# A change to a kernel

A Trainium2 kernel in Tile. Each change is traced through the code before it is run; then its result is given, and at the end why.

## The inputs

From the reference program:

~~~python
D_MODEL = 1024
BATCH = 1
SEQ = 512
DEPTH = 2
GRID_W = 64
CTX_LEN = 256
N_MIXERS = 3
Q_BLOCK = 128
ROPE_BASE = 10000.0
NORM_EPS = 1e-6
DIFF_DH = 64
DIFF_HEADS = D_MODEL // (2 * DIFF_DH)
GQA_DH = 128
GQA_HEADS = D_MODEL // GQA_DH
GQA_KV_HEADS = max(GQA_HEADS // 4, 1)
GQA_GROUP = GQA_HEADS // GQA_KV_HEADS
GLA_HEADS = 4
GLA_DK = D_MODEL // 2
GLA_DV = D_MODEL
GLA_DK_H = GLA_DK // GLA_HEADS
GLA_DV_H = GLA_DV // GLA_HEADS
GLA_GATE_RANK = 16
GLA_TAU = 16.0
GLA_CHUNK = 64
FFN_HIDDEN = ((8 * D_MODEL // 3 + 255) // 256) * 256
N_A = len(range(0, DEPTH, N_MIXERS))
N_B = len(range(1, DEPTH, N_MIXERS))
N_C = len(range(2, DEPTH, N_MIXERS))
kernel_name = 'hybrid_diff_gqa_gla_prefix_dit'
~~~

The reference program's inputs, by name, type and shape:

~~~text
x: float32 [1, 512, 1024]
c: float32 [1, 1024]
ctx: float32 [1, 256, 1024]
c_ctx: float32 [1024]
ada_w: float32 [2, 1024, 6144]
ada_b: float32 [2, 6144]
norm1_g: float32 [2, 1024]
norm2_g: float32 [2, 1024]
ffn_w_gu: float32 [2, 1024, 5632]
ffn_w_down: float32 [2, 2816, 1024]
diff_w_in: float32 [1, 1024, 3072]
diff_w_out: float32 [1, 1024, 1024]
diff_q_norm: float32 [1, 64]
diff_k_norm: float32 [1, 64]
diff_lambda_q1: float32 [1, 64]
diff_lambda_k1: float32 [1, 64]
diff_lambda_q2: float32 [1, 64]
diff_lambda_k2: float32 [1, 64]
diff_subln: float32 [1, 128]
gqa_w_in: float32 [1, 1024, 1536]
gqa_w_out: float32 [1, 1024, 1024]
gqa_q_norm: float32 [1, 128]
gqa_k_norm: float32 [1, 128]
gla_w_in: float32 [0, 1024, 3072]
gla_gate_w1_fwd: float32 [0, 1024, 16]
gla_gate_w2_fwd: float32 [0, 16, 512]
gla_gate_b_fwd: float32 [0, 512]
gla_gate_w1_bwd: float32 [0, 1024, 16]
gla_gate_w2_bwd: float32 [0, 16, 512]
gla_gate_b_bwd: float32 [0, 512]
gla_out_norm: float32 [0, 256]
gla_w_out: float32 [0, 1024, 1024]
~~~

## The kernel

This version passes the check below. Parts that the changes do not touch are left out, as marked.

~~~python
import math
from contextlib import ExitStack, nullcontext
import concourse.bass as bass
import concourse.tile as tile
from concourse import mybir
from concourse.masks import make_identity
from concourse._compat import with_exitstack
F32 = mybir.dt.float32
F32R = mybir.dt.float32r
I32 = mybir.dt.int32
AF = mybir.ActivationFunctionType
ALU = mybir.AluOpType
AX = mybir.AxisListType
PSUM = bass.MemoryType.PSUM
P = 128
D = 1024
KC = D // P
SEQ = 512
CTX = 256
T = SEQ + CTX
NLAT = SEQ // P
NTB = T // P
HID = 2816
NHC = HID // P
# ... lines 25 to 29 left out
DIFF_DH = 64
DIFF_HEADS = D // (2 * DIFF_DH)
GQA_DH = 128
GQA_HEADS = D // GQA_DH
GQA_KV = max(GQA_HEADS // 4, 1)
GQA_GROUP = GQA_HEADS // GQA_KV
# ... lines 36 to 44 left out
):
    nc = tc.nc
    V, S, G, PE = nc.vector, nc.scalar, nc.gpsimd, nc.tensor
    def dma(dst, src, pin=False):
        d = nc.sync.dma_start(dst, src)
        if pin:
            tc.keep_in_program_order(d)
    const = ctx.enter_context(tc.tile_pool(name="const", bufs=1))
    rawp = ctx.enter_context(tc.tile_pool(name="rawp", bufs=3))
    small = ctx.enter_context(tc.tile_pool(name="small", bufs=3))
    adap = ctx.enter_context(tc.tile_pool(name="adap", bufs=2))
    psum = {
        name: ctx.enter_context(tc.tile_pool(name=f"ps{name}", bufs=2, space=PSUM, reuse_waits="tile"))
        for name in "SPT"
    }
    def raw_tile(name, k, n):
        t = rawp.tile([P, 2048], F32, tag="raw", name=name)
        return t[:, : k * n].rearrange("p (k n) -> p k n", k=k)
    def ps2(name):
        return psum["S"].tile([P, 2, 512], F32, tag="psS", name=name)
    def psb(name, pool="P"):
        return psum[pool].tile([P, 512], F32, tag=f"ps{pool}", name=name)
    pools = {}
    def slab(tag, dt, name, k=1):
        pool, bufs = pools[tag]
        t = pool.tile([P, 2048], dt, tag=tag, name=name, bufs=bufs)
        return t if k == 1 else t.rearrange("p (k n) -> p k n", k=k)
# ... lines 72 to 83 left out
    def mm3(ps, lhi, llo, rhi, rlo, start, stop):
        PE.matmul(ps, lhi, rhi, start=start, stop=False)
        PE.matmul(ps, lhi, rlo, start=False, stop=False)
        PE.matmul(ps, llo, rhi, start=False, stop=stop)
# ... lines 88 to 90 left out
        V.scalar_tensor_tensor(r, m, 1.5, r, op0=ALU.add, op1=ALU.mult)
    def rstd_start(ss, n, width, name):
        m = small.tile([P, width], F32, tag=f"m{width}", name=f"m_{name}")
        r = small.tile([P, width], F32, tag=f"r{width}", name=f"r_{name}")
        V.tensor_scalar(m, ss, 1.0 / n, EPS, op0=ALU.mult, op1=ALU.add)
        S.activation(r, m, AF.Ln)
        S.activation(r, r, AF.Exp, scale=-0.5)
# ... lines 98 to 102 left out
    def x_src(tb):
        return x_in[0, tb * P : (tb + 1) * P, :] if tb < NLAT else ctx_in[0, (tb - NLAT) * P : (tb - NLAT + 1) * P, :]
    class Part:
        def __init__(self, tiles, c0=0, n=None):
            self.tiles, self.cols, self.per = tiles, slice(c0, None if n is None else c0 + n), KC // len(tiles)
        def k(self, k, cols=None):
            return self.tiles[k // self.per][:, k % self.per, cols or self.cols]
        def q(self, q):
            k0 = 4 * q % self.per
            return self.tiles[4 * q // self.per][:, k0 : k0 + 4, self.cols]
    class Act:
        def __init__(self, pfx, lat, cx=None):
            self.t = {}
            self.t[0] = [Part([slab(t, F32R, f"{pfx}lat{h}{q}", 4) for q, t in enumerate(ts)]) for h, ts in zip("hl", lat)]
            if cx:
                self.t[1] = [Part([slab(t, F32R, f"{pfx}ctx{h}", KC)]) for h, t in zip("hl", cx)]
# ... lines 119 to 128 stand in the diff
    ap_e = ape_es.enter_context(tc.tile_pool(name="ape", bufs=1, reuse_waits="tile"))
    ap_v = ape_es.enter_context(tc.tile_pool(name="apv", bufs=1, reuse_waits="tile"))
    es = ExitStack()
    npool = es.enter_context(tc.tile_pool(name="np0", bufs=2, reuse_waits="tile"))
    tb_order = [4, 5, 0, 1, 2, 3]
    xt0 = {tb: npool.tile([P, D], F32, tag="xt", name=f"xt{tb}") for tb in tb_order[:2]}
    R_C, R_CC, R_SUB = 0, 8, 16
    rows_c = npool.tile([P, P], F32, tag="rowsc", name="rows_c", bufs=1)
    dma(rows_c[0:8, :], c_in.rearrange("o (k p) -> (o k) p", p=P))
    dma(rows_c[8:16, :], cctx_in.rearrange("(k p) -> k p", p=P))
    dma(rows_c[16:17, :], subln)
    for tb in tb_order[:2]:
        dma(xt0[tb], x_src(tb))
# ... lines 142 to 151 left out
    ps = psb("ps_rowsc", "T")
# ... lines 153 to 155 left out
    cond = const.tile([P, KC, 32], F32, name="cond")
# ... lines 157 to 167 left out
    def gate_load(which):
        g = slab("gate", F32, f"gate0{which}", 2)
        for s in range(2):
            dma(g[:, s, :], grow0[which, s].partition_broadcast(P))
        gates[0, which] = g
    def ada_gate(j):
        ev = ada_mm(0, j, "P")
        row = adap.tile([P, 512], F32, tag="adaev", name=f"adarow0_{j}")
        dma(row[0:2, :], ada_b[0, j * 512 : j * 512 + 512].partition_broadcast(2))
        ps = psb(f"ps_adag0_{j}")
# ... lines 178 to 180 left out
    def ada_steps(l, j, cs, pool, tag, accs):
        accs += [pool.tile([P, 512], F32, tag=tag, name=f"adacc{l}_{j}_{s}") for s in cs]
        for half in range(2):
# ... lines 184 to 193 left out
    def ada_acc(*args):
        accs = []
        for _ in ada_steps(*args, accs):
            pass
        return accs
    def ada_cols(l, j, accs):
        n = len(accs)
        ps = psb(f"ps_adac{l}_{j}")
        for i in range(4):
            for x, acc in enumerate(accs):
                PE.matmul(ps[:, i * n + x : i * n + x + 1], acc[:, i * P : (i + 1) * P], ones_m[:, 0:1], start=True, stop=True)
        b0 = R_B + l * 48 + 4 * j
        V.scalar_tensor_tensor(
            mod[l][:, 4 * j : 4 * j + 4, :n], ps[:, : 4 * n].rearrange("p (i s) -> p i s", i=4), float(P),
            cols[:, b0 : b0 + 4].unsqueeze(2).to_broadcast([P, 4, n]), op0=ALU.mult, op1=ALU.add)
        if j in (3, 9):
            ada_scale(l, j // 6, ns=n)
    def ada_row(l, j, dst, acc):
        row = adap.tile([P, 512], F32, tag="adaev", name=f"adarow{l}_{j}")
        dma(row[0:1, :], ada_b[l : l + 1, j * 512 : j * 512 + 512])
        ps = psb(f"ps_adar{l}_{j}")
        PE.matmul(ps[0:1, :], ones_m[:, 0:1], acc, start=True, stop=True)
        V.scalar_tensor_tensor(row[0:1, :], ps[0:1, :], float(P), row[0:1, :], op0=ALU.mult, op1=ALU.add)
        dma(dst, row[0:1, :])
    def ada_mm(l, j, bank, wp=()):
        ps = psb(f"ps_ada{l}_{j}", bank)
        for half in range(2):
            if half in wp:
                w = npool.tile([P, 4, 512], F32, tag="aw", name=f"adaw{l}_{j}_{half}", bufs=4)
# ... lines 223 to 230 left out
        ev = adap.tile([P, 512], F32, tag="adaev", name=f"adaev{l}_{j}")
        (S.copy if bank == "P" else V.tensor_copy)(ev, ps)
        return ev
    def ada_chunk(l, j, ev=None, bank="P", wp=()):
        if ev is None:
            ev = ada_mm(l, j, bank, wp)
# ... lines 237 to 243 left out
    def ada_scale(l, which, k0=0, nk=KC, ns=2):
# ... lines 245 to 253 left out
        S.activation(xs, xt, AF.Square, accum_out=ss)
        r = rstd_act(ss, D, 1, f"n{nm}")
        V.tensor_scalar(xs, xt, r, None, op0=ALU.mult)
        return xs
    def norm_t(xs, tb, l, which, banks=None):
# ... lines 259 to 264 left out
                pt = psb(nm, "T") if q or l + which == 2 else ps2(nm)[:, 0, :]
# ... lines 266 to 269 left out
    last_v, last_s, last_m = [None], [None], [None]
    def norm_mod(xs, src, tb, l, which, nv=4):
# ... lines 272 to 284 left out
    def norm_m(xs, src, tb, l, which, hi, lo, nv=4):
# ... lines 286 to 290 left out
    def norm_b(xs, tb, l, which, hi, lo, banks=None):
        norm_m(xs, norm_t(xs, tb, l, which, banks), tb, l, which, hi, lo)
    class Forms:
        def __init__(self, l, halves, tiles):
            self.l, self.halves, self.tiles, self.ht, self.late = l, halves, tiles, {}, []
        def put(self, name, j, src, eng):
            if name not in self.tiles:
                self.late.append((name, j, src, eng))
                return
            t, cs = self.tiles[name], slice(j * P, j * P + P)
            S.copy(t[:, 0, :, cs], src)
            last_v[0] = eng.tensor_sub(t[:, 1, :, cs], src, t[:, 0, :, cs])
        def rest(self, tiles):
            self.tiles.update(tiles)
            for a in sorted(self.late, key=lambda a: a[0]):
                self.put(*a)
        def done(self, xs, tb, banks=None):
            ht = norm_mod(xs, norm_t(xs, tb, self.l, 1, banks), tb, self.l, 1)
            half = 0 if tb in self.halves[0] else 1
            j = self.halves[half].index(tb)
            lo, hi = ht[:, 0:4, :], ht[:, 4:8, :]
            self.ht[half, j] = (lo, hi)
            if half == 0:
                self.put("b11", j, lo, V)
                self.put("b21", j, hi, G)
            else:
                b11, b21 = self.ht[0, j]
                self.put("b22", j, hi, G)
                V.tensor_sub(b11, lo, b11)
                self.put("t1", j, b11, V)
                V.tensor_sub(lo, hi, lo)
                V.tensor_sub(hi, hi, b11)
                self.put("t2", j, hi, G)
                V.tensor_sub(b21, b21, hi)
                self.put("t3", j, lo, V)
                self.put("t4", j, b21, G)
# ... lines 327 to 334 left out
    def o_acc(wt, act, ch, tb, ks, nm):
        ah, al = act.blk(tb)
        ps = psb(f"pso{nm}{ch}{tb}")
# ... lines 338 to 341 left out
    def out_proj(wt, tags, xt, act, tbs, w_dram, g, nm, after, part):
        for ch in range(2):
            if (ch, 0) not in wt:
                o_weights(wt, tags, w_dram, nm, ch)
            for tb in tbs if ch else [t for t in tbs if t not in part] + list(part):
# ... lines 347 to 349 left out
                cs = slice(ch * 512, ch * 512 + 512)
                tmp = xtp.tile([P, 512], F32, tag="xtmp", name=f"xo{nm}{ch}{tb}")
# ... lines 352 to 359 left out
    def ffn(l, xt, act, tbs, g, tags, mid, before, extra, after):
# ... lines 361 to 364 left out
        def down(pi, acts, wd, tbs=tbs):
            for tb in tbs:
                s = 0 if tb < NLAT else 1
                ts_ = slice(tb * P, (tb + 1) * P)
                for ch in range(2):
                    cs = slice(ch * 512, ch * 512 + 512)
# ... lines 371 to 374 left out
                    tmp = xtp.tile([P, 512], F32, tag="xtmp", name=f"xd{l}_{pi}_{tb}_{ch}")
# ... lines 376 to 379 left out
        sil = None
# ... lines 381 to 393 left out
        def load(hc):
            if hc < NHC:
                w = wraw[hc] = raw_tile(f"gu{l}_{hc}", KC, 256)
                for u in range(2):
                    c0 = u * HID + hc * P
                    dma(w[:, :, u * P : u * P + P], w_gu[l, :, c0 : c0 + P].rearrange("(k p) n -> p k n", p=P))
                if hc % PIECE == 0:
                    wraw[hc, "d"] = raw_tile(f"wd{l}_{hc}", PIECE, D)
                    dma(wraw[hc, "d"], w_down[l, hc * P : (hc + PIECE) * P, :].rearrange("(k p) n -> p k n", p=P))
        st = {}
# ... lines 404 to 408 left out
            return whi, wlo, ps2(f"psgu{nm}"), psb(f"psgc{nm}", "T") if ncx else None
# ... lines 410 to 419 left out
        def early(hc, segs):
# ... lines 421 to 423 left out
            half = [[(0, slice(i, i + 256))] for i in range(0, SEQ, 256)]
# ... lines 425 to 434 left out
        for pi, piece in enumerate(pieces):
            for ci, hc in enumerate(piece):
# ... lines 437 to 453 left out
                if sil is None:
                    sil = slab(tags["sil"], F32, f"sil{l}", 2)
# ... lines 456 to 459 left out
                if ci == 0:
                    if tags["a"] is None:
                        aa = slab(tags["al"], F32R, f"a{l}_{pi}", 4)
                        acts = [[aa[:, x * 2 + c, :] for c in range(2)] for x in range(2)]
                    else:
                        acts = []
                        for x in "hl":
                            t = slab(tags["a"] if x == "h" else tags["al"], F32R, f"a{x}{l}_{pi}")
                            acts.append([t[:, c * width : c * width + width] for c in range(2)])
                    wd = [slab("w", F32R, f"d{x}{l}_{pi}", 2) for x in "hl"]
                S.copy(acts[0][ci], sl)
                if hc == NHC - 1 and l + 1 < DEPTH:
                    tc.keep_in_program_order(S.preload_act_table_set("natural_log_exp_and_others"))
                last_v[0] = V.tensor_sub(acts[1][ci], sl, acts[0][ci])
                with tc.issue_after(last_s[0].ins) if pi == 1 else nullcontext():
                    split(wd[0][:, ci, :], wd[1][:, ci, :], wr[:, ci, :])
                if pending is not None:
                    if before is not None:
                        before()
                        before = None
                    cut = len(tbs) - (2 if pi == len(pieces) - 1 else 0)
                    if ci == 0:
                        down(*pending, tbs[:cut])
                    elif cut < len(tbs):
                        down(*pending, tbs[cut:])
            pending = (pi, acts, wd)
        down(*pending)
    RHS = {1: "b11", 2: "b21", 3: "b22", 4: "t4", 5: "t1", 6: "t2", 7: "t3"}
    PLEAD = 7
    def product_order():
        o = [(0, 1), (0, 2), (1, 1), (1, 2), None, (2, 1), (2, 2), (0, 5), (0, 6), (0, 3), (0, 7), (1, 5), (0, 4), (1, 6), (1, 3), (1, 7)]
        o += [(1, 4), (2, 5), (2, 6), (2, 3), (2, 7)]
# ... lines 492 to 498 stand in the diff
        def load(hc):
            if hc < NHC and hc not in raw:
                w = raw[hc] = raw_tile(f"gu{l}_{hc}", KC, 256)
                for u in range(2):
                    c0 = u * HID + hc * P
                    dma(w[:, :, u * P : u * P + P], w_gu[l, :, c0 : c0 + P].rearrange("(k p) n -> p k n", p=P))
        def prep(hc, n):
            w = raw[hc]
            r11, r12, r21, r22 = [w[:, k : k + 4, u : u + P] for u in (0, P) for k in (0, 4)]
            s1 = st_tile(hc)
            if n == 5:
                adds[0].tensor_add(s1, r21, r22)
                adds[1].tensor_sub(r21, r11, r21)
            elif n == 6:
                adds[2].tensor_sub(r11, s1, r11)
# ... lines 514 to 520 stand in the diff
            S.copy(t[:, 0], src)
            (G if n == 4 else V).tensor_sub(t[:, 1], src, t[:, 0])
            if n == 4:
                load(hc + 3)
        def put(hc, half, src):
            dma(a_dram[hc, :, half, :], src)
        preps = [e for e in order if e]
        nprep, puts = 0, []
        for hc in range(3):
            load(hc)
        for i, e in enumerate(order):
            if e is None:
                mid()
                continue
            hc, n = e
            while nprep <= min(i + PLEAD, len(preps) - 1):
                prep(*preps[nprep])
                nprep += 1
            while puts and puts[0][0] <= i - 2:
                put(*puts.pop(0)[1:])
# ... lines 541 to 547 stand in the diff
            w, x = wform.pop((hc, n)), F.tiles[RHS[n]]
            for k in range(4):
                for a_, b_ in ((0, 0), (0, 1), (1, 0)):
                    last_m[0] = PE.matmul(
# ... lines 552 to 558 stand in the diff
                V.tensor_add(g1, ps, c1)
                S.activation(g1, g1, AF.Silu)
            elif n == 5:
                S.copy(c5, ps)
            elif n == 6:
                S.copy(c2, ps)
            elif n == 3:
                V.tensor_add(g2, ps, c2)
                S.activation(g2, g2, AF.Silu)
            elif n == 7:
                V.tensor_add(u2, ps, c5)
                last_v[0] = V.tensor_mul(g2, g2, u2)
                puts.append((i, hc, 1, g2))
# ... lines 572 to 607 stand in the diff
                if b == "S":
                    t = ps2(f"psd{l}_{tb}")
                    ps[tb] = [t[:, 0, :], t[:, 1, :]]
                else:
                    ps[tb] = [psb(f"psd{l}_{tb}_{ch}", b) for ch in range(2)]
# ... lines 613 to 638 stand in the diff
        for kh in range(2):
            w = raw_tile(f"dw{h}_{kh}", 4, 384)
            for i in range(3):
                dma(
                    w[:, :, i * P : (i + 1) * P],
                    dw_in[0, kh * 512 : kh * 512 + 512, i * D + h * P : i * D + h * P + P].rearrange("(k p) n -> p k n", p=P))
            wtile[h, "raw", kh] = w
    def d_split(h, kq):
        w = wtile[h, "raw", kq // 2][:, 2 * (kq % 2) : 2 * (kq % 2) + 2, :]
        hi = apw.tile([P, 2, 384], F32R, tag="dwh", name=f"dwh{h}_{kq}", bufs=WBUF)
        lo = apw.tile([P, 2, 384], F32R, tag="dwl", name=f"dwl{h}_{kq}", bufs=WBUF)
        S.copy(hi, w)
        for k in range(2):
            (V if h == 1 or h == 0 and k == 0 else G).tensor_sub(lo[:, k, :], w[:, k, :], hi[:, k, :])
        wtile[h, kq] = (hi, lo)
    ctab = ap_e.tile([P, 2, NTB, DIFF_DH], F32, name="ctab")
    stab = ap_e.tile([P, 2, NLAT, DIFF_DH], F32, name="stab")
    g64 = npool.tile([P, 2, DIFF_DH], F32, tag="g64", name="g64", bufs=1)
    def load_rows():
        rows = npool.tile([P, P], F32, tag="rowsn", name="rows_n", bufs=1)
        dma(rows[0:16, :], norm1_g.rearrange("l (k p) -> (l k) p", p=P))
        dma(rows[16:32, :], norm2_g.rearrange("l (k p) -> (l k) p", p=P))
        dma(rows[32:128, :], ada_b.rearrange("l (k p) -> (l k) p", p=P))
        ps = psb("ps_rows", "T")
# ... lines 663 to 672 left out
        V.reduce_sum(lsum, lprod, axis=AX.X)
        S.activation(lsum, lsum, AF.Exp)
        V.tensor_sub(lam, lsum[:, 0:1], lsum[:, 1:2])
        V.tensor_scalar(lam, lam, LAMBDA_INIT, None, op0=ALU.add)
# ... lines 677 to 693 left out
    def prep(tb):
        xs = norm_a(npool.tile([P, D], F32, tag="xs", name=f"xs{tb}"), xt0[tb], tb, 0, 0)
        pt = norm_t(xs, tb, 0, 0)
        xk = xt0[tb].rearrange("p (q k n) -> p q k n", q=2, n=P)
        V.tensor_copy(xk[:, 0], pt[0])
        S.copy(xk[:, 1], pt[1])
    for tb in tb_order[:2]:
# ... lines 701 to 712 left out
    ev0 = ada_mm(0, 0, "T", (0, 1))
    load_rows()
    ada_chunk(0, 0, ev=ev0, bank="T")
# ... lines 716 to 720 left out
    for tb in tb_order[:2]:
# ... lines 722 to 725 left out
    for tb in tb_order[:2]:
# ... lines 727 to 729 left out
        for e, tb in enumerate(tbs_):
            xt0[tb] = x2[:, e, :]
    for tb in tb_order[2:]:
# ... lines 733 to 735 left out
    for tb in tb_order[2:]:
        hi, lo = h0.blk(tb)
        if tb % 2 == 0:
            xsl = npool.tile([P, 2, D], F32, tag="aw", name=f"xs{tb}", bufs=4)
        xs = xsl[:, tb % 2, :]
        norm_b(norm_a(xs, xt0[tb], tb, 0, 0), tb, 0, 0, hi, lo)
    es.close()
    dram = ctx.enter_context(tc.tile_pool(name="dram", bufs=1, space=bass.MemoryType.DRAM))
# ... lines 744 to 746 left out
    ap = es.enter_context(tc.tile_pool(name="ap", bufs=1, reuse_waits="tile"))
    gates = {}
    grow0 = dram.tile([2, 2, D], F32, name="grow0")
    grow = dram.tile([2, D], F32, name="grow")
# ... lines 751 to 754 left out
    def mk_ada1(j):
        acc = lambda: ada_acc(1, j, (0, 1) if j < 4 else (0,), adap, "adaev")
        if j // 2 % 3 == 2:
            dst = grow[j // 6 : j // 6 + 1, (j % 2) * 512 : (j % 2) * 512 + 512]
            return acc, lambda accs: ada_row(1, j, dst, accs[0])
        return acc, lambda accs: ada_cols(1, j, accs)
    NB = NTB
    ktile, qtile, vtile, dst, pst, ot = {}, {}, {}, {}, {}, {}
    def d_proj(h, bi):
        tb = tb_order[bi]
        ah, al = h0.blk(tb)
        ps = psb(f"psp{h}_{tb}", "P")
# ... lines 767 to 776 left out
    def d_norm(h, bi):
        tb = tb_order[bi]
        qk = dst[h, bi]
        t1 = ap_e.tile([P, 4, DIFF_DH], F32, tag="t1", name=f"t1_{h}_{tb}", bufs=3)
        ss = small.tile([P, 4], F32, tag="ss4", name=f"ss4_{h}_{tb}")
        S.activation(t1, qk, AF.Square)
        V.reduce_sum(ss, t1, axis=AX.X)
        m_, r = rstd_start(ss, DIFF_DH, 4, f"qk{h}_{tb}")
        dst[h, bi] = (qk, t1, m_, r)
    def d_rope(h, bi):
        tb = tb_order[bi]
        qk, t1, m_, r = dst[h, bi]
# ... lines 789 to 793 left out
        if tb < NLAT:
            t2 = ap_e.tile([P, 4, DIFF_DH], F32, tag="t2", name=f"t2_{h}_{tb}")
            v5 = lambda t: t.rearrange("p g (a h q) -> p g a h q", a=2, h=2)
            for i in range(2):
                gs = slice(2 * i, 2 * i + 2)
                st = stab[:, i, tb].rearrange("p (a h q) -> p a h q", a=2, h=2)
# ... lines 800 to 805 left out
    def d_dup(h, bi):
        tb = tb_order[bi]
        t1 = dst[h, bi]
# ... lines 809 to 815 left out
        tb = tb_order[bi]
        khl, qd = dst.pop((h, bi))
        pk = psb(f"pkq{h}_{tb}", "T")
# ... lines 819 to 831 left out
        tb = tb_order[bi]
# ... lines 833 to 836 left out
                ps = psum["S"].tile([P, 2, 512], F32, tag="psS", name=f"pS{h}_{tb}_{m_}")
# ... lines 838 to 843 left out
            ps = psum["S"].tile([P, 2, 512], F32, tag="psS", name=f"pS{h}_{tb}")
# ... lines 845 to 850 left out
        tb = tb_order[bi]
# ... lines 852 to 870 left out
                ap.tile([P, NTB, 2 * P], F32R, tag=f"aT{x}", name=f"aT{x}{h}_{bi}") for x in "hl"]
# ... lines 872 to 877 left out
        po = psb(f"po{h}_{bi}", "T")
# ... lines 879 to 892 left out
        pm = psum["S"].tile([P, 2, 512], F32, tag="psS", name=f"pm{h}")
# ... lines 894 to 900 left out
        S.activation(sq, mt, AF.Ln, scale=-2.0)
        S.activation(sq, sq, AF.Exp, scale=-0.5)
# ... lines 903 to 909 left out
        V.scalar_tensor_tensor(sq, mt, 1.5, sq, op0=ALU.add, op1=ALU.mult)
        V.scalar_tensor_tensor(o, o, sub_col, sq, op0=ALU.mult, op1=ALU.mult)
# ... lines 912 to 925 left out
    def transpose_probs(a, nk, hi, lo, nm, banks="TT"):
# ... lines 927 to 938 left out
    oT = None
    NSLOT = DIFF_HEADS * NB
    LEAD = NB + 1
    if True:
        for n in range(-LEAD, NSLOT + NB + 3):
# ... lines 944 to 972 left out
            if m < NSLOT:
                d_proj(hm, bm)
            if bi == 5 and 1 <= h <= DIFF_HEADS:
                o_mean(h - 1)
            if bm == 5 and hm + 1 < DIFF_HEADS and n < NSLOT:
                d_split(hm + 1, 3)
            if 0 <= m - 2 < NSLOT:
# ... lines 980 to 988 stand in the diff
    o_weights(wt, wtags, dw_out[0], "0", 0)
    for j in range(6, 10):
        ada0(j)
    for j in (4, 5, 10, 11):
        ada_gate(j)
    for h0_ in range(0, NSPILL, 2):
        w = raw_tile(f"ol{h0_}", 2, T)
        for h in (h0_, h0_ + 1):
            dma(w[:, h - h0_, :], o_spill[h])
        for h in (h0_, h0_ + 1):
            for s, sl in ((0, slice(0, SEQ)), (1, slice(SEQ, T))):
                hi, lo = oT.t[s]
# ... lines 1001 to 1014 stand in the diff
        t = slab("xc" if pr[0] == 4 else "x", F32, f"x{pr[0]}", 2)
# ... lines 1016 to 1022 stand in the diff
            if tb is not None:
                nq.append((tb, norm_a(xslot(tb), xt[tb], tb, l, which)))
            while len(nq) > (0 if flush else lag) and (flush or tb != hold):
                b, xs = nq.pop(0)
                finish(xs, b)
        return after
    def slots(tags, nm, ring=False):
        free = []
        def slot(tb):
            while tags and (ring or not free):
                t = slab(tags.pop(0), F32, f"xs{nm}_{len(tags)}", 2)
                free.extend([t[:, 0, :], t[:, 1, :]])
            free.append(free.pop(0))
            return free[-1] if ring else free.pop()
# ... lines 1037 to 1058 stand in the diff
    if True:
        def norm_rope(ps, nh, tb, i, nm, also=None):
            if not temps:
                t_ = raw_tile("gtemp", 1, 2048)[:, 0, :]
                temps.extend(t_[:, i * 512 : i * 512 + 512].rearrange("p (h d) -> p h d", h=4) for i in range(4))
            q, t1 = [t[:, :nh, :] for t in temps[:2]]
            temps[:] = temps[2:] + temps[:2]
            ss = small.tile([P, nh], F32, tag=f"gss{nh}", name=f"gss{nm}")
            S.copy(q, ps.rearrange("p (h d) -> p h d", h=nh))
            if also:
                split_psum(*also)
            S.activation(t1, q, AF.Square)
            V.reduce_sum(ss, t1, axis=AX.X)
            m_, r = rstd_start(ss, GQA_DH, nh, f"g{nm}")
            if tb < NLAT:
                t2 = xtp.tile([P, 512], F32, tag="xtmp", name=f"gu{nm}").rearrange("p (h d) -> p h d", h=4)[:, :nh, :]
                v5 = lambda t: t.rearrange("p g (a h q) -> p g a h q", a=2, h=2)
                st = gst[:, i, tb, :].rearrange("p (a h q) -> p a h q", a=2, h=2)
                for a in range(2):
                    for hf in range(2):
                        G.tensor_mul(
                            v5(t2)[:, :, a, hf, :], v5(q)[:, :, a, 1 - hf, :],
                            st[:, a, hf, :].unsqueeze(1).to_broadcast([P, nh, GQA_DH // 4]))
# ... lines 1082 to 1086 left out
            if tb < NLAT:
                for h in range(nh):
                    V.scalar_tensor_tensor(
                        t1[:, h, :], t2[:, h, :], r[:, h : h + 1], t1[:, h, :], op0=ALU.mult, op1=ALU.add)
            return t1
        def g_weights(c0, nm, tags):
            wt = []
            for kh in range(2):
                w = raw_tile(f"gw{nm}{kh}", 4, 512)
                dma(w, gw_in[0, kh * 512 : kh * 512 + 512, c0 : c0 + 512].rearrange("(k p) n -> p k n", p=P))
                hi, lo = [slab(tags[kh], F32R, f"gw{x}{nm}{kh}", 4) for x in "hl"]
                for k in range(4):
                    split(hi[:, k, :], lo[:, k, :], w[:, k, :])
                    wt.append((hi[:, k, :], lo[:, k, :]))
            return wt
        def g_proj(wt, tb, nm):
            ah, al = h1.blk(tb)
            ps = psb(f"psg{nm}{tb}", "P")
            for k in range(KC):
                hi, lo = wt[k]
                mm3(ps, ah.k(k), al.k(k), hi, lo, k == 0, k == KC - 1)
            return ps
        def tr(t_, nh, dsts, nm):
            pt = psb(f"pt{nm}", "T")
            for h in range(nh):
# ... lines 1112 to 1118 stand in the diff
        rt = rt[:, :1024].rearrange("p (c t d) -> p c t d", c=2, t=NLAT)
        dma(rt, rope128)
        for i, v in enumerate((gq_norm, gk_norm)):
            dma(g128[:, i, :], v[0].partition_broadcast(P))
        V.tensor_scalar(g128[:, 0, :], g128[:, 0, :], GQA_DH ** -0.5, None, op0=ALU.mult)
        for i in range(2):
            gb = g128[:, i, :].unsqueeze(1).to_broadcast([P, NLAT, GQA_DH])
            V.tensor_mul(gct[:, i], rt[:, 0], gb)
            for hf in range(2):
# ... lines 1128 to 1130 left out
                V.tensor_mul(
                    d_[:, :, :, hf, :], s_[:, :, :, hf, :],
                    g_[:, :, 1 - hf, :].unsqueeze(1).to_broadcast([P, NLAT, 2, GQA_DH // 4]))
        def g_step(pc, tb, pend):
                ps = g_proj(wt, tb, pc)
                if pend is not None:
                    tr(*pend)
                ts_ = slice(tb * P, (tb + 1) * P)
                if pc == "kv":
                    k_ = norm_rope(ps[:, :256], GQA_KV, tb, 1, f"k{tb}", (vv[0][:, tb, :], vv[1][:, tb, :], ps[:, 256:512]))
                    return (k_, GQA_KV, [t[:, :, ts_] for t in kT], f"k{tb}")
                else:
                    q_ = norm_rope(ps, 4, tb, 0, f"q{pc}{tb}")
                    return (q_, 4, [t[:, :, ts_] for t in qT[pc]], f"q{pc}{tb}")
# ... lines 1145 to 1151 stand in the diff
                    pend = g_step(pc, tb, pend)
    pbuf = []
# ... lines 1154 to 1160 stand in the diff
        gst_, pends = {}, []
        tr_at = {2: 0, 3: 1, 5: 2, 7: 3}
        for n in range(NU + LAG):
            h, tb = divmod(n, NLAT)
            if n in tr_at:
                tr(*pends[tr_at[n]])
            if n < NLAT:
                pends.append(g_step(1, n, pend if n == 0 else None))
            if n < NU:
                kv = h // GQA_GROUP
                ts_ = slice(tb * P, (tb + 1) * P)
                ps = psum["S"].tile([P, 2, 512], F32, tag="psS", name=f"pgS{h}_{tb}")
                for o, ks in ((ps[:, 0, :], slice(0, SEQ)), (ps[:, 1, :CTX], slice(SEQ, T))):
                    mm3(o, qT[h // 4][0][:, h % 4, ts_], qT[h // 4][1][:, h % 4, ts_], kT[0][:, kv, ks], kT[1][:, kv, ks], True, True)
                gst_[n] = [ps.rearrange("p a n -> p (a n)")[:, :T]]
            todo = []
# ... lines 1177 to 1183 stand in the diff
                p, l_ = softmax_exp([pbuf[n % 4]], gst_[n], T, f"g{n}")
            finish_lo(todo)
            if n < NU:
                rl = small.tile([P, 1], F32, tag="rl1", name=f"rlg{n}")
                V.reciprocal(rl, l_)
                G.tensor_scalar(p[0], p[0], rl, 0.0, op0=ALU.mult, op1=ALU.add)
                gst_[n] = p[0]
            if n - LAG >= 0 and tb2 % 2 == 1:
                kv = h2_ // GQA_GROUP
                po = psb(f"pgo{n}", "P")
                vs = slice(kv * P, kv * P + P)
                for kb in range(NTB):
                    mm3(po[:, :256], vv[0][:, kb, vs], vv[1][:, kb, vs], aT[0][:, kb, :], aT[1][:, kb, :], kb == 0, kb == NTB - 1)
                os_ = slice((tb2 - 1) * P, (tb2 + 1) * P)
                split_psum(oT1.t[0][0].k(h2_, os_), oT1.t[0][1].k(h2_, os_), po[:, :256])
            if n == NLAT + 2:
                g = slab("gate", F32, "gate1", 2)
# ... lines 1201 to 1226 stand in the diff
    row = np.repeat(np.arange(rows), GRID_W)
    col = np.tile(np.arange(GRID_W), rows)
    half = head_dim // 2
    inv = (ROPE_BASE ** (-np.arange(0, half, 2, dtype=np.float32) / np.float32(half))).astype(np.float32)
    ang = []
    for pos in (row, col):
        a = pos.astype(np.float32)[:, None] * inv[None, :]
# ... lines 1234 to 1237 left out
    return np.ascontiguousarray(tab.reshape(2, NLAT, P, head_dim).transpose(2, 0, 1, 3))
_INS = [
    "x", "c", "ctx", "c_ctx", "ada_w", "ada_b", "norm1_g", "norm2_g", "ffn_w_gu", "ffn_w_down",
# ... lines 1241 to 1243 left out
def kernel(**inputs):
# ... lines 1245 to 1250 left out
    vals += [("rope64", _rope_tables(DIFF_DH)), ("rope128", _rope_tables(GQA_DH))]
    for name, a in vals:
        arrays[f"in_{name}_dram"] = a
        args.append(nc.dram_tensor(f"in_{name}_dram", a.shape, mybir.dt.from_np(a.dtype), kind="ExternalInput").ap())
    args.append(nc.dram_tensor("out_0_dram", (1, SEQ, D), F32, kind="ExternalOutput").ap())
# ... lines 1256 to 1259 left out
~~~

## The check

Each version is built for the chip and then run in the instruction-level simulator with its race detector on. The run must end, and the outputs must be finite and agree with the reference within bounds. A version can fail by a data race, a semaphore race, a deadlock, NaN or inf, wrong values, a read of memory that it has not written, or a refusal by the build. The simulator fills memory that was never written with NaN and refuses most reads of bytes that still belong to an earlier tile. Tile gives a tile its slot at its first write; tiles of one tag take their slots in the order in which the code first writes them, while other ready work may be reordered; a deadlock over slots is found when the kernel is built.

## Change 1, to the kernel above

~~~diff
--- before.py
+++ after.py
@@ -119,10 +119,17 @@
         def blk(self, tb):
             s, o = (0, tb) if tb < NLAT else (1, tb - NLAT)
             return [Part(t.tiles, o * P, P) for t in self.t[s]]
-    h0p = ctx.enter_context(tc.tile_pool(name="h0p", bufs=1, side="right", reuse_waits="tile"))
-    for t_ in "cde":
-        pools[t_] = (h0p, 2)
-    h0 = Act("h0", ("dd", "ee"), "cc")
+    h0_es = ExitStack()
+    h0p = h0_es.enter_context(tc.tile_pool(name="h0p", bufs=2, side="right", reuse_waits="tile"))
+    class Act0(Act):
+        def __init__(self, pfx):
+            self.t = {0: [], 1: []}
+            for x in "hl":
+                t = h0p.tile([P, KC * T], F32R, tag="h", name=f"{pfx}{x}")
+                lat_ = t[:, : KC * SEQ].rearrange("p (k n) -> p k n", k=KC)
+                self.t[0].append(Part([lat_[:, :4], lat_[:, 4:]]))
+                self.t[1].append(Part([t[:, KC * SEQ :].rearrange("p (k n) -> p k n", k=KC)]))
+    h0 = Act0("h0")
     apw_es = ExitStack()
     apw = apw_es.enter_context(tc.tile_pool(name="apw", bufs=1, side="right", reuse_waits="tile"))
     ape_es = ExitStack()
@@ -492,7 +499,7 @@
         for h in range(3, NHC):
             o += [(h, 1), (h - 1, 4), (h, 2), (h, 5), (h, 6), (h, 3), (h, 7)]
         return o + [(NHC - 1, 4)]
-    def ffn_up(l, F, ev_tile, st_tile, a_dram, adds, mid):
+    def ffn_up(l, F, ev_tile, st_tile, a_dram, adds, mid, step, own):
         th = len(F.halves[0]) * P
         order = product_order()
         raw, wq, wform, ev, psA, psC = {}, [], {}, {}, {}, {}
@@ -514,7 +521,10 @@
             elif n == 3:
                 adds[3].tensor_sub(r12, r12, r11)
             src = {1: r11, 2: r12, 5: s1, 6: r11, 3: r12, 7: r21, 4: r22}[n]
-            if not wq:
+            t = own(hc, n)
+            if t is not None:
+                wq.append(t.rearrange("p (x k n) -> p x k n", x=2, k=4))
+            elif not wq:
                 t = slab("w", F32R, f"wf{l}_{hc}_{n}", 2).rearrange("p a (x k n) -> p a x k n", x=2, k=4)
                 wq.extend([t[:, 0], t[:, 1]])
             t = wform[hc, n] = wq.pop(0)
@@ -541,7 +551,6 @@
             if n == 1:
                 t = [psb(f"psu{l}_{hc}{x}") for x in "ab"] if hc == 2 else ps2(f"psu{l}_{hc}")
                 psA[hc] = t if hc == 2 else [t[:, 0, :], t[:, 1, :]]
-                ev[hc] = ev_tile(hc)
             if n == 5:
                 psC[hc] = psb(f"psc{l}_{hc}", "T")
             ps = {2: lambda: psA[hc][1], 3: lambda: psC[hc], 5: lambda: psC[hc]}.get(n, lambda: psA[hc][0])()[:, :th]
@@ -552,7 +561,9 @@
                         ps, w[:, a_, k, :], x[:, b_, k, :],
                         start=(n in (1, 2, 5) and k == 0 and a_ + b_ == 0),
                         stop=(k == 3 and a_ == 1), skip_group_check=n in (3, 4, 6, 7))
-            c1, c2, c5, g1, g2, u2 = [ev[hc][:, e * th : e * th + th] for e in range(6)]
+            for e_ in {1: (0,), 2: (3,), 5: (2,), 6: (1,), 3: (4,), 7: (5,), 4: ()}[n]:
+                ev[hc, e_] = ev_tile(hc, e_)
+            c1, c2, c5, g1, g2, u2 = [ev.get((hc, e_)) for e_ in range(6)]
             if n == 1:
                 S.copy(c1, ps)
             elif n == 2:
@@ -572,36 +583,49 @@
             else:
                 last_v[0] = V.tensor_mul(g1, g1, ps)
                 puts.append((i, hc, 0, g1))
+            step(i)
         for a in puts:
             put(*a[1:])
         if l + 1 < DEPTH:
             tc.keep_in_program_order(S.preload_act_table_set("natural_log_exp_and_others"))
-    def ffn_down(l, xt, halves, g, a_dram, a_tile, banks, lo_eng, step, after):
+    def ffn_down(l, xt, halves, g, a_dram, a_tile, banks, lo_eng, after):
         th = len(halves[0]) * P
+        seq = [(half, k) for half in range(2) for k in range(NHC)]
+        raws, aw, ww = {}, {}, {}
+        def load(i):
+            if i >= len(seq):
+                return
+            half, k = seq[i]
+            if k % 4 == 0:
+                n = min(4, NHC - k)
+                r = raws["a", half, k] = raw_tile(f"ar{l}_{half}_{k}", 4, th)[:, :n]
+                dma(r, a_dram[k : k + n, :, half, :].rearrange("k p n -> p k n"))
+            if k % 2 == 0:
+                r = raws["w", half, k] = raw_tile(f"wd{l}_{half}_{k}", 2, D)
+                dma(r, w_down[l, k * P : (k + 2) * P, :].rearrange("(k p) n -> p k n", p=P))
+        def prep(i):
+            if i >= len(seq):
+                return
+            half, k = seq[i]
+            if k % 4 == 0:
+                r = raws.pop(("a", half, k))
+                n = r.shape[1]
+                t = a_tile(half * ((NHC + 3) // 4) + k // 4).rearrange("p (x k n) -> p x k n", x=2, k=4)
+                S.copy(t[:, 0, :n], r)
+                V.tensor_sub(t[:, 1, :n], r, t[:, 0, :n])
+                for e in range(n):
+                    aw[half, k + e] = (t[:, 0, e], t[:, 1, e])
+            r = raws["w", half, k - k % 2][:, k % 2]
+            t = slab("w", F32R, f"wd{l}_{half}_{k}x", 2)
+            S.copy(t[:, 0], r)
+            lo_eng.tensor_sub(t[:, 1], r, t[:, 0])
+            ww[half, k] = (t[:, 0], t[:, 1])
+        PREP, LOAD, TAIL = 3, 5, 2
+        for i in range(LOAD):
+            load(i)
+        for i in range(PREP):
+            prep(i)
         for half, tbs in enumerate(halves):
-            items, aw, ww = [], {}, {}
-            def prep(k):
-                if k >= NHC:
-                    return
-                if k % 4 == 0:
-                    n = min(4, NHC - k)
-                    r = raw_tile(f"ar{l}_{half}_{k}", 4, th)[:, :n]
-                    dma(r, a_dram[k : k + n, :, half, :].rearrange("k p n -> p k n"))
-                    t = a_tile(half, k).rearrange("p (x k n) -> p x k n", x=2, k=4)
-                    S.copy(t[:, 0, :n], r)
-                    V.tensor_sub(t[:, 1, :n], r, t[:, 0, :n])
-                    for e in range(n):
-                        aw[k + e] = (t[:, 0, e], t[:, 1, e])
-                if k % 2 == 0:
-                    r = raw_tile(f"wd{l}_{half}_{k}", 2, D)
-                    dma(r, w_down[l, k * P : (k + 2) * P, :].rearrange("(k p) n -> p k n", p=P))
-                    ww["raw"] = r
-                t = slab("w", F32R, f"wd{l}_{half}_{k}x", 2)
-                S.copy(t[:, 0], ww["raw"][:, k % 2])
-                lo_eng.tensor_sub(t[:, 1], ww["raw"][:, k % 2], t[:, 0])
-                ww[k] = (t[:, 0], t[:, 1])
-            for k in range(3):
-                prep(k)
             ps = {}
             for j, tb in enumerate(tbs):
                 b = banks[half][j]
@@ -613,26 +637,28 @@
             def mms(k, tb, ch):
                 j = tbs.index(tb)
                 ts_, cs = slice(j * P, j * P + P), slice(ch * 512, ch * 512 + 512)
-                mm3(ps[tb][ch], aw[k][0][:, ts_], aw[k][1][:, ts_], ww[k][0][:, cs], ww[k][1][:, cs], k == 0, k == NHC - 1)
-            def out(tb, ch):
-                s = 0 if tb < NLAT else 1
-                cs = slice(ch * 512, ch * 512 + 512)
-                tmp = xtp.tile([P, 512], F32, tag="xtmp", name=f"xd{l}_{tb}_{ch}")
-                V.tensor_mul(tmp, ps[tb][ch], gates[g][:, s, cs])
-                last_v[0] = V.tensor_add(xt[tb][:, cs], xt[tb][:, cs], tmp)
-                after(tb, ch)
-            TAIL = 2
+                a, w = aw[half, k], ww[half, k]
+                mm3(ps[tb][ch], a[0][:, ts_], a[1][:, ts_], w[0][:, cs], w[1][:, cs], k == 0, k == NHC - 1)
             for k in range(NHC - TAIL):
-                prep(k + 3)
+                load(half * NHC + k + LOAD)
+                prep(half * NHC + k + PREP)
                 for tb in tbs:
                     for ch in range(2):
                         mms(k, tb, ch)
-                step(half, k)
+            for k in range(NHC - TAIL, NHC):
+                load(half * NHC + k + LOAD)
+            prep(half * NHC + NHC - TAIL + PREP)
             for tb in tbs:
                 for ch in range(2):
                     for k in range(NHC - TAIL, NHC):
                         mms(k, tb, ch)
-                    out(tb, ch)
+                    s = 0 if tb < NLAT else 1
+                    cs = slice(ch * 512, ch * 512 + 512)
+                    tmp = xtp.tile([P, 512], F32, tag="xtmp", name=f"xd{l}_{tb}_{ch}")
+                    V.tensor_mul(tmp, ps[tb][ch], gates[g][:, s, cs])
+                    last_v[0] = V.tensor_add(xt[tb][:, cs], xt[tb][:, cs], tmp)
+                    after(tb, ch)
+            prep(half * NHC + NHC - 1 + PREP)
     wtile = {}
     WBUF = 7
     def d_load(h):
@@ -980,9 +1006,12 @@
                 d_tr(*divmod(m - 2, NB))
             if m == NSLOT - 1:
                 apw_es.close()
-                oT = Act("oT0", ("dd", "ee"), "cc")
-    s2 = ctx.enter_context(tc.tile_pool(name="s2", bufs=1, side="right", reuse_waits="tile"))
-    pools.update(w=(s2, 4), f=(s2, 1))
+                oT = Act0("oT0")
+    s2_es = ExitStack()
+    s2 = s2_es.enter_context(tc.tile_pool(name="s2", bufs=1, side="right", reuse_waits="tile"))
+    pools.update(w=(s2, 4))
+    def half_slab(name, dt=F32):
+        return s2.tile([P, 1024], dt, tag="fa", name=name, bufs=2)
     es.close()
     ape_es.close()
     wt, wtags = {}, ("ww", "ww")
@@ -1001,14 +1030,18 @@
                 split(hi.k(h), lo.k(h), w[:, h - h0_, sl])
     NPAC = 4
     part = {}
-    pac = slab("f", F32, "pac", 4)
+    pac = [half_slab(f"pac{i}").rearrange("p (k n) -> p k n", k=2) for i in range(NPAC // 2)]
     for i, tb in enumerate(tb_order[:NPAC]):
         ps = o_acc(wt, oT, 0, tb, range(NSPILL), "0p")
-        part[tb] = pac[:, i, :]
+        part[tb] = pac[i // 2][:, i % 2, :]
         S.copy(part[tb], ps)
     xtp = ctx.enter_context(tc.tile_pool(name="xtp", bufs=2, reuse_waits="tile"))
     s3 = ctx.enter_context(tc.tile_pool(name="s3", bufs=1, reuse_waits="tile"))
-    pools.update(gate=(s3, 1), x=(s3, 2), l=(s3, 4), k=(s3, 2), xc=(s3, 1), g=(s3, 2))
+    pools.update(gate=(s3, 1), x=(s3, 2), xc=(s3, 1))
+    up_es, m_es = ExitStack(), ExitStack()
+    bfp = up_es.enter_context(tc.tile_pool(name="bfp", bufs=1, reuse_waits="tile"))
+    eva = up_es.enter_context(tc.tile_pool(name="eva", bufs=2, reuse_waits="tile"))
+    mp = m_es.enter_context(tc.tile_pool(name="mp", bufs=3, reuse_waits="tile"))
     gate_load(0)
     xt = {}
     for pr in ((4, 5), (0, 1), (2, 3)):
@@ -1016,7 +1049,6 @@
         for e, tb in enumerate(pr):
             xt[tb] = t[:, e, :]
             dma(xt[tb], x_src(tb))
-    h2 = Act("h2", ("ll", "ll"), "kk")
     def mk_after(l, which, xslot, finish, lag, hold=None):
         nq = []
         def after(tb, flush=False):
@@ -1037,22 +1069,79 @@
         return slot
     def finish_to(l, which, act):
         return lambda xs, tb: norm_b(xs, tb, l, which, *act.blk(tb))
-    after = mk_after(0, 1, slots(["g", "f"], "01", True), finish_to(0, 1, h2), 1, NLAT - 1)
+    HALVES = ([4, 5, 0], [1, 2, 3])
+    TH = 3 * P
+    form_view = lambda t: t.rearrange("p (x k n) -> p x k n", x=2, k=4)
+    F0 = Forms(0, HALVES, {
+        n: form_view(bfp.tile([P, 8 * TH], F32R, tag=n, name=f"hf0{n}", bufs=1)) for n in ("b11", "b21", "b22")})
+    after = mk_after(0, 1, lambda tb: mp.tile([P, D], F32, tag="m", name=f"xs01{tb}") if tb in HALVES[0] else half_slab(f"xs01{tb}"), lambda xs, tb: F0.done(xs, tb), 1, NLAT - 1)
     out_proj(wt, wtags, xt, oT, tb_order, dw_out[0], gates[0, 0], "0", after, part)
+    tt = [h0p.tile([P, KC * T], F32R, tag="h", name=f"tf{i}") for i in range(2)]
+    F0.rest({n: form_view(tt[i // 2][:, i % 2 * 8 * TH : i % 2 * 8 * TH + 8 * TH]) for i, n in enumerate(("t1", "t2", "t3", "t4"))})
     lat = list(range(NLAT))
-    h1 = []
-    def after0(tb, ch):
-        if ch == 0:
-            return
-        if not h1:
-            h1.append(Act("h1", ("ll", "ll"), "kk"))
-            h1.append(mk_after(1, 0, slots(["w", "f"], "10", True), finish_to(1, 0, h1[0]), 1))
-        h1[1](tb)
-    tags0 = dict(gu="cd", a="g", al="e", sil="f")
-    ffn(0, xt, h2, tb_order, (0, 1), tags0, lambda: after(None, True), lambda: gate_load(1), [mk_ada1(j) for j in (0, 1, 2, 3, 6, 7, 8, 9, 4, 5, 10, 11)], after0)
-    h1[1](None, True)
-    h1 = h1[0]
-    kT = [slab("e", F32R, f"kT{x}")[:, : GQA_KV * T].rearrange("p (k n) -> p k n", k=GQA_KV) for x in "hl"]
+    def ada_work(js):
+        for j in js:
+            cs = (0, 1) if j < 4 else (0,)
+            accs = [adap.tile([P, 512], F32, tag="adaev", name=f"adacc1_{j}_{s}") for s in cs]
+            for k0 in range(0, KC, 2):
+                w = half_slab(f"adw{j}_{k0}").rearrange("p (k n) -> p k n", k=2)
+                dma(w, ada_w[1, k0 * P : (k0 + 2) * P, j * 512 : j * 512 + 512].rearrange("(k p) n -> p k n", p=P))
+                yield
+                with tc.issue_after(last_v[0].ins):
+                    for k in range(2):
+                        for s, acc in zip(cs, accs):
+                            c = cond[:, k0 + k, s : s + 1]
+                            if k0 + k == 0:
+                                V.tensor_scalar(acc, w[:, k, :], c, None, op0=ALU.mult)
+                            else:
+                                V.scalar_tensor_tensor(acc, w[:, k, :], c, acc, op0=ALU.mult, op1=ALU.add)
+            yield
+            with tc.issue_after(last_m[0].ins):
+                if j // 2 % 3 == 2:
+                    ada_row(1, j, grow[j // 6 : j // 6 + 1, (j % 2) * 512 : (j % 2) * 512 + 512], accs[0])
+                else:
+                    ada_cols(1, j, accs)
+    ada_it = ada_work((0, 1, 2, 3, 6, 7, 8, 9, 4, 5, 10, 11))
+    ada_n = [0]
+    def ada_step(i):
+        while ada_n[0] < (i - 14) // 2:
+            ada_n[0] += 1
+            next(ada_it, None)
+    a0 = dram.tile([NHC, P, 2, TH], F32, name="a0")
+    def mid0():
+        after(None, True)
+        m_es.close()
+        gate_load(1)
+        evb.append(up_es.enter_context(tc.tile_pool(name="evb", bufs=2, reuse_waits="tile")))
+    evb = []
+    st0 = eva.tile([P, 2, 4, P], F32, tag="st", name="st0", bufs=1)
+    def ev0(hc, e):
+        n = ("c1", "c2", "c5", "g1", "g2", "u2")[e]
+        return (eva if e in (0, 3) else evb[0]).tile([P, TH], F32, tag=n, name=f"{n}0_{hc}")
+    ffn_up(
+        0, F0, ev0, lambda hc: st0[:, hc % 2], a0, (G, G, G, G), mid0, ada_step,
+        lambda hc, n: eva.tile([P, 8 * P], F32R, tag="fw", name=f"wf0_{hc}_{n}", bufs=1) if hc == 0 and n == 1 else None)
+    for _ in ada_it:
+        pass
+    up_es.close()
+    a2t = h0p.tile([P, KC * T], F32R, tag="h", name="a2t")
+    s3b = ctx.enter_context(tc.tile_pool(name="s3b", bufs=1, reuse_waits="tile"))
+    pools.update(l=(s3b, 4), k=(s3b, 2), g=(s3b, 2))
+    h1 = Act("h1", ("ll", "ll"), "kk")
+    after = mk_after(
+        1, 0, slots(["g", "g"], "10", True),
+        lambda xs, tb: norm_b(xs, tb, 1, 0, *h1.blk(tb), banks="P" if tb in HALVES[0] else None), 1)
+    ffn_down(
+        0, xt, HALVES, (0, 1), a0, lambda i: a2t[:, i % 2 * 8 * TH : i % 2 * 8 * TH + 8 * TH],
+        (("S", "S", "P"), ("T", "S", "S")), G, lambda tb, ch: after(tb) if ch else None)
+    after(None, True)
+    s2_es.close()
+    h0_es.close()
+    cde = ctx.enter_context(tc.tile_pool(name="cde", bufs=1, side="right", reuse_waits="tile"))
+    pools.update({t_: (cde, 2) for t_ in "cde"})
+    s2b = ctx.enter_context(tc.tile_pool(name="s2b", bufs=1, side="right", reuse_waits="tile"))
+    pools.update(w=(s2b, 4), f=(s2b, 1))
+    kT = [slab("c", F32R, f"kT{x}")[:, : GQA_KV * T].rearrange("p (k n) -> p k n", k=GQA_KV) for x in "hl"]
     vv = [slab("g", F32R, f"vv{x}")[:, : GQA_KV * T].rearrange("p (t n) -> p t n", t=NTB) for x in "hl"]
     qT = {}
     temps = []
@@ -1112,7 +1201,7 @@
                 PE.transpose(pt[:, h * P : (h + 1) * P], t_[:, h, :], ident)
             split_psum(dsts[0], dsts[1], pt[:, : nh * P].rearrange("p (h n) -> p h n", n=P))
         pend = None
-        wt = g_weights(GQA_HEADS * GQA_DH, "kv", "cd")
+        wt = g_weights(GQA_HEADS * GQA_DH, "kv", "ed")
         gct, gst = [t.rearrange("p (i t d) -> p i t d", i=2, t=NLAT) for t in (lambda t: (t[:, :1024], t[:, 1024:]))(slab("gate", F32, "gtab"))]
         rt = raw_tile("rope128", 1, 2048)[:, 0, :]
         g128 = rt[:, 1024:1280].rearrange("p (i d) -> p i d", i=2)
@@ -1145,7 +1234,7 @@
         for tb in tb_order:
             pend = g_step("kv", tb, pend)
         for pc in range(2):
-            wt = g_weights(512 * pc, pc, ("ww", "cd")[pc])
+            wt = g_weights(512 * pc, pc, ("ww", "ed")[pc])
             qT[pc] = [slab("kw"[pc], F32R, f"qT{pc}{x}", 4) for x in "hl"]
             if pc == 0:
                 for tb in lat:
@@ -1154,7 +1243,7 @@
     for t_ in ("f", "xc"):
         pbuf += [t[:, :T] for t in (lambda t: (t[:, 0, :], t[:, 1, :]))(slab(t_, F32, f"p_{t_}", 2))]
     oT1 = Act("oT1", ("ll", "ll"))
-    wto, wtags = {}, ("dk", "wc")
+    wto, wtags = {}, ("dk", "we")
     LAG = 2
     NU = GQA_HEADS * NLAT
     if True:
@@ -1177,7 +1266,7 @@
             if n - LAG >= 0:
                 h2_, tb2 = divmod(n - LAG, NLAT)
                 if tb2 % 2 == 0:
-                    aT = [slab(t_, F32R, f"gaT{t_}{n}")[:, : NTB * 2 * P].rearrange("p (k n) -> p k n", k=NTB) for t_ in ("ww", "cc")[(n - LAG) // 2 % 2]]
+                    aT = [slab(t_, F32R, f"gaT{t_}{n}")[:, : NTB * 2 * P].rearrange("p (k n) -> p k n", k=NTB) for t_ in ("ww", "ee")[(n - LAG) // 2 % 2]]
                 qs = slice((tb2 % 2) * P, (tb2 % 2) * P + P)
                 todo = transpose_probs(gst_.pop(n - LAG), NTB, aT[0][:, :, qs], aT[1][:, :, qs], f"g{n}", "TT" if n % 2 else "TP")
             if n < NU:
@@ -1201,26 +1290,16 @@
                 for i in range(2):
                     dma(g[:, i, :], grow[i].partition_broadcast(P))
                     gates[1, i] = g[:, i : i + 1, :]
-    HALVES1 = ([0, 1], [2, 3])
-    TH1 = 2 * P
-    form1 = lambda n, t: slab(t, F32R, f"hf1{n}", 2).rearrange("p x (k n) -> p x k n", k=4)
-    F1 = Forms(1, HALVES1, {n: form1(n, t) for n, t in (("b11", "e"), ("b21", "e"), ("b22", "g"), ("t1", "g"), ("t2", "d"), ("t3", "d"), ("t4", "k"))})
-    after = mk_after(
-        1, 1, slots(["xc", "f"], "11"), lambda xs, tb: F1.done(xs, tb), 1, NLAT - 1)
+    h3 = Act("h3", ("dd", "cc"))
+    after = mk_after(1, 1, slots(["f", "xc"], "11", True), finish_to(1, 1, h3), 1, NLAT - 1)
     out_proj(wto, wtags, xt, oT1, lat, gw_out[0], gates[1, 0], "1", after, {})
-    st1 = slab("k", F32, "st1").rearrange("p (s k n) -> p s k n", s=4, k=4)
-    a1 = dram.tile([NHC, P, 2, TH1], F32, name="a1")
-    ffn_up(
-        1, F1, lambda hc: slab("l", F32, f"ev1_{hc}"), lambda hc: st1[:, hc % 4], a1, (G, G, V, V),
-        lambda: after(None, True))
+    tags1 = dict(gu="gk", a=None, al="l", sil="l")
     def store(tb, ch):
         last = tb == NLAT - 1
         if ch or last:
             cs = slice(ch * 512 if last else 0, ch * 512 + 512)
             dma(out[0, tb * P : (tb + 1) * P, cs], xt[tb][:, cs])
-    ffn_down(
-        1, xt, HALVES1, (1, 1), a1, lambda half, k: slab("l", F32R, f"a21_{half}_{k}"),
-        (("S", "S"), ("P", "T")), G, lambda half, k: None, store)
+    ffn(1, xt, h3, lat, (1, 1), tags1, lambda: after(None, True), None, [], store)
 def _rope_tables(head_dim):
     import numpy as np
     rows = SEQ // GRID_W
~~~

### Trace

1. Hunks in diff order.
 - `h0p`: was 6 slabs under tags c/d/e. Now one tag "h", `bufs=2`, each `[P, KC*T]` F32R, opened on `h0_es`. `Act0` cuts lat and ctx parts out of it.
 - `ffn_up`: new `step`, `own`; `ev_tile(hc, e_)` gives one tile per term instead of one slab per hc.
 - `ffn_down`: one stream over both halves, with `load`/`prep` look-ahead 5 and 3; `step` is gone.
 - `oT = Act0("oT0")`; `s2` on its own stack, tag f replaced by tag "fa" (2 x 4096 B); `pac` split into two half slabs.
 - `s3` shrinks to gate/x/xc; pools `bfp`, `eva`, `mp`, later `evb`.
 - Layer 0 FFN becomes `Forms` + `ffn_up` + `ffn_down`, with `F0.rest`, `mid0`, `ada_work`. PSUM pools S, P, T are touched.
 - After it: `s3b`, `cde`, `s2b`; GQA tags renamed c/d/e.
 - Layer 1 FFN goes back to `ffn` with `h3`.

2. Space. `h0p`: 2 x 24576 = 49152 B, formerly 6 x 8192 = 49152. `s2`: 32768 + 8192 = 40960, as before. Left side, formerly 12 slabs = 98304 B in `s3`. Now `s3` 32768; `bfp` 3 x 12288 = 36864; `eva` c1 and g1 2 x 2 x 1536 = 6144, st 4096, fw 4096; `mp` 12288. Sum 96256. `evb` later needs 4 x 2 x 1536 = 12288, exactly what `mp` gave back. `s3b` is 8 slabs = 65536, with `s3` 98304. Nothing grows, and stacks close last-in first-out (`m_es` before `evb`, `s2_es` before `h0_es`).

3. Shapes. `form_view` on 8*384 = 3072 columns gives x=2, k=4, n=384. `tt[i // 2][:, i % 2 * 8 * TH : ...]` uses 6144 = 8*768 columns, the whole tile. `own` gives 1024 columns = 2*4*128, and `wq.pop(0)` takes it. Closed.

4. Do the per-term tiles exist before use? n=1 makes c1, n=2 g1, n=5 c5, n=6 c2, n=3 g2, n=7 u2. Reads: n=2 reads c1; n=3 reads c2 after 6; n=7 reads c5 and g2; n=4 reads g1. In the order (0,5),(0,6),(0,3),(0,7),(0,4) every write comes first. `evb[0]` is first touched at (0,5), index 7, and `mid0` fills `evb` at index 4. Closed.

5. Late puts. With t1..t4 absent from `tiles`, `put` stores the source. In `done` for half 1, b11 is last changed before `put("t1"...)`, lo and hi before t3 and t2, b21 before t4. The stored views keep their final values until `F0.rest`.

6. Tag "fa" order: pac0, pac1, xs1, xs2, xs3, then adw. Could xs3 wait on xs1, whose late puts come later in the code? xs1 is released by copies into `tt`, and `tt` needs only the oT slots, freed by the `out_proj` matmuls. None of those needs xs3, and ready work may pass the blocked `norm_a`. No cycle here.

7. Which row blocks are still unnormalised when `ffn_up` starts? `mk_after(..., 1, NLAT - 1)`: after tb 4 the queue is [4]; after 5, block 4 goes; after 0, 5; after 1, 0; after 2, 1, leaving [2]. At tb=3, `tb != hold` is false, so the queue is [2, 3]. They are finished by `after(None, True)` in `mid0`, index 4 of the order.

8. PSUM S at that moment. The pool has `bufs=2`, tag psS. `t = [psb(...) ...] if hc == 2 else ps2(f"psu{l}_{hc}")`: (0,1) takes slot 0 and (1,1) takes slot 1; both are written at indices 0 and 2, before the None. Matmuls n = 6, 7, 4 all land on `psA[hc][0]`, so psu0 lives until (0,4), index 12, and psu1 until (1,4), index 16. Earlier psS tiles have no such late readers.

9. What does the flush ask for? `F0.done(xs, tb)` leaves `banks=None` and calls `norm_t(xs, 2, 0, 1, None)`. The printed line is `pt = psb(nm, "T") if q or l + which == 2 else ps2(nm)[:, 0, :]`. Here l + which = 1, so at q=0 the condition is false and `ps2(nm)` is taken: a third psS tile, in code order after psu0 and psu1. The lines just above are left out. Judging by the indentation and by the new call with `banks="P"`, the printed line is the branch for no banks; that they give block 2 another bank is not shown.

10. Can psu0 or psu1 be freed without that tile? psu0 needs (0,6), (0,7), (0,4), whose right operands are `RHS[6]="t2"`, `RHS[7]="t3"`, `RHS[4]="t4"`. The matmul reads `x[:, b_, k, :]`, all 384 columns. Half 1 is [1, 2, 3], so columns 128..383 are blocks 2 and 3, written only by `done` for tb 2 and 3, and `done` starts from `norm_t`'s psS tile. psu1 needs (1,6), (1,7), (1,4), with the same operands. So the transpose of block 2 waits for a psS slot, the slot waits for the last product of hc 0 or 1, and that product waits for block 2.

11. Could reordering avoid it? Tiles of one tag are first written in code order, so the transpose cannot take a slot ahead of psu0 and psu1. `ps2` takes from no other pool. P is idle then (hc 2 comes after the None) and T is free too, but line 265 picks S at q=0 whatever is free. The earlier layer 1 use of `Forms` had l + which = 2 and took T for both halves, so it never met this case.

12. PSUM P and the ada work: psu2a/psu2b hold P until (2,4), index 22. `ada_step` makes its sixth `next` at (i-14)//2 = 6, i = 26, the first `ps_adac`. No conflict. `adaev`: two accs, or one acc plus one row, in two slots. Closed.

13. `ffn_down`: half 0 puts 4 and 5 in S and 0 in P; `norm_b` with "P" waits only for block 0's own evacuation, whose matmuls need no later tile. Raw loads run ahead of three buffers, and each wait ends with a `prep` that needs no later load. Layer 1 with `h3` in "dd"/"cc" has its slots from aT "ee" and qT "kw" kept apart. No earlier failure.

14. Weighing. Space, shapes and late copies close. The psS cycle of steps 7 to 10 holds on every schedule if the visible bank choice is the one used with `banks=None`; the remaining doubt is the left-out lines before it. A cycle over slots is found when the kernel is built, so it comes before any wrong value. The forecast is a deadlock over the S slots at `mid0`.

Verdict before the run: it deadlocks (chance of passing: 10 in 100).

### Result

The version deadlocked.

~~~text
DeadlockException: Deadlock detected!
Tile pt0120_6749 (needed by I-6750, InstMatmult from kernel.py::275) is waiting for a slot of tag 'psS' of pool 'psS' (bufs=2); all of that tag's slots are held by psu0_0_6679, psu0_1_6715.
Tile adw0_0_7049 (needed by I-7050, InstDMACopy from kernel.py::49) is waiting for a slot of tag 'fa' of pool 's2' (bufs=2); all of that tag's slots are held by xs012_6558, xs013_6622.
Tile gu0_4_6884 (needed by I-6885, InstDMACopy from kernel.py::49) is waiting for a slot of tag 'raw' of pool 'rawp' (bufs=3); all of that tag's slots are held by gu0_1_6649, gu0_2_6652, gu0_3_6823.
Tile wf0_1_3_6846 (needed by I-6847, InstTensorCopy from kernel.py::531) is waiting for a slot of tag 'w' of pool 's2' (bufs=4); all of that tag's slots are held by wf0_0_4_6820, wf0_0_6_6676, wf0_0_7_6712, wf0_2_2_6668.
Tile g10_2_6861 (needed by I-6862, InstTensorTensor from kernel.py::570) is waiting for a slot of tag 'g1' of pool 'eva' (bufs=2); all of that tag's slots are held by g10_0_6709, g10_1_6746.
If the tiles on a line above must be live at the same time, raise bufs= for their tag or give some of them another tag.
  line 1335, in kernel: with tile.TileContext(nc, schedule_with_timeline_sim=True) as tc:
~~~

## Trying a fix

Steps 8 to 10 found it: `psu0_0` and `psu0_1` hold both `psS` slots, and `pt0120` wants a third for block 2, on which their products with t2, t3 and t4 depend. The `fa`, `raw`, `w` and `g1` lines are further waits. Blocks 2 and 3 need other banks; P is idle at `mid0`. A separate printed slip: `prep(22)` overwrites chunk 4 before `mms(19)` reads it.

~~~diff
--- before.py
+++ after.py
@@ -1075,5 +1075,5 @@
     F0 = Forms(0, HALVES, {
         n: form_view(bfp.tile([P, 8 * TH], F32R, tag=n, name=f"hf0{n}", bufs=1)) for n in ("b11", "b21", "b22")})
-    after = mk_after(0, 1, lambda tb: mp.tile([P, D], F32, tag="m", name=f"xs01{tb}") if tb in HALVES[0] else half_slab(f"xs01{tb}"), lambda xs, tb: F0.done(xs, tb), 1, NLAT - 1)
+    after = mk_after(0, 1, lambda tb: mp.tile([P, D], F32, tag="m", name=f"xs01{tb}") if tb in HALVES[0] else half_slab(f"xs01{tb}"), lambda xs, tb: F0.done(xs, tb, "P" if tb in (2, 3) else None), 1, NLAT - 1)
     out_proj(wt, wtags, xt, oT, tb_order, dw_out[0], gates[0, 0], "0", after, part)
     tt = [h0p.tile([P, KC * T], F32R, tag="h", name=f"tf{i}") for i in range(2)]
@@ -1125,5 +1125,5 @@
         pass
     up_es.close()
-    a2t = h0p.tile([P, KC * T], F32R, tag="h", name="a2t")
+    a2t = [h0p.tile([P, KC * T], F32R, tag="h", name=f"a2t{i}") for i in range(2)]
     s3b = ctx.enter_context(tc.tile_pool(name="s3b", bufs=1, reuse_waits="tile"))
     pools.update(l=(s3b, 4), k=(s3b, 2), g=(s3b, 2))
@@ -1133,5 +1133,5 @@
         lambda xs, tb: norm_b(xs, tb, 1, 0, *h1.blk(tb), banks="P" if tb in HALVES[0] else None), 1)
     ffn_down(
-        0, xt, HALVES, (0, 1), a0, lambda i: a2t[:, i % 2 * 8 * TH : i % 2 * 8 * TH + 8 * TH],
+        0, xt, HALVES, (0, 1), a0, lambda i: a2t[i // 2 % 2][:, i % 2 * 8 * TH : i % 2 * 8 * TH + 8 * TH],
         (("S", "S", "P"), ("T", "S", "S")), G, lambda tb, ch: after(tb) if ch else None)
     after(None, True)
~~~

Blocks 2 and 3 no longer ask for `psS`, and their P tiles come before `psu2` in code order, so the cycle opens. The four activation regions use both existing `h` slots, so chunk 6 lands on chunk 2, already spent, and space stays equal. The left-out branch for `banks` likely takes "P" as the later `norm_b` call does. The main risk is a further fault, in layer 1 tags or values, hidden until now. Chance of passing: 77 in 100.

The patched version passed the check.

The build and simulator run confirm the bank change and accept "P" for `banks`, which rested on left-out lines of `norm_t`. The patch cures the slot cycle for the check and keeps the change; it moves the transposes of blocks 2 and 3 off S. Whether both halves of each block now take P rests on left-out lines. The four regions for `a2t` follow from the order of `prep` and `mms`, but no run tested them alone, and the patched version was not run on a chip.

## Why change 1 failed

The deciding rule is Tile's slot order: tiles of one tag are first written in code order, so a tile that comes third in a tag of two slots waits for one of the first two, however much other ready work is reordered. Before the change layer 0 used `ffn`, and layer 1's `ffn_up` had l + which = 2, which took T.

The second fault is one of order in the code. `ffn_down` calls `prep(half * NHC + k + PREP)` before the `mms` of the same `k`. With two regions chosen by `i % 2`, six chunks per half and a last chunk of only two blocks, chunks 4 and 6 share a region and lie only six blocks apart, so at k = 19 the copy comes first and the product reads the other half's activations. Tile keeps that order, so it would give wrong values and no deadlock. The old `prep(k)` stopped at `NHC` and never crossed the halves. No run shows this fault alone.

On a chip. The build stops while the instructions are being ordered, so no program exists and nothing reaches a chip.

The trace in hindsight. Steps 7 to 10 decided it. Step 9 rested on left-out lines of `norm_t` for the choice of bank with `banks=None`; the message settles that doubt, since the waiting tile is in psS.

Step 12 is false in "psu2a/psu2b hold P until (2,4), index 22". Only psu2a does; psu2b is used by n = 2 alone and is free after its `V.tensor_add` at (2,2), which itself waits for a g1 slot.

Step 13 followed the slots of `ffn_down` but not the regions inside `a2t`, so it missed that `prep(22)` overwrites chunk 4 before the products of k = 19 read it. The patched version passed, so the later stages hold no further fault that the check finds.

To carry over. When work that feeds later products is flushed in the middle of a product order, check that the flush takes no slot of a tag whose slots are all held by tiles whose last use needs the flushed result. When a look-ahead is carried across a loop boundary, recount which region each short last chunk leaves in use.
